# A change to a kernel

A Trainium2 kernel in Tile for eight cores. Each change is traced through the code before it is run; then its result is given, and at the end why.

## The inputs

From the reference program:

~~~python
D_MODEL = 1024
BATCH = 1
SEQ = 256
DEPTH = 2
HEAD_DIM = 64
A_HEADS = 4
MOBA_BLOCK = 256
MOBA_TOPK = 3
MOBA_Q_CHUNK = 128
B_HEADS = 8
B_KV_HEADS = 2
WINDOW = 128
C_HEADS = 4
SB_Q_BLOCK = 128
MEM_LEN = 256
X_HEADS = 4
X_HEAD_DIM = 128
D_FF = 2816
N_EXPERTS = 8
TOP_K = 2
D_FF_EXPERT = 3584
ROPE_THETA = 10000.0
EPS = 1e-6
N_BRANCH = 3
A_W = A_HEADS * HEAD_DIM
B_QW = B_HEADS * HEAD_DIM
B_KVW = B_KV_HEADS * HEAD_DIM
C_W = C_HEADS * HEAD_DIM
X_W = X_HEADS * X_HEAD_DIM
IN_W = 3 * A_W + B_QW + 2 * B_KVW + 3 * C_W + N_BRANCH * D_MODEL
N_DENSE = (DEPTH + 1) // 2
N_MOE = DEPTH // 2
kernel_name = "hybrid_moba_swa_stickbreak_gated_moe"
F32 = jnp.float32
_drawn_inputs = setup_float32
def setup_float32(seed: int = 0) -> dict:
    key = jax.random.key(0)
    ks = jax.random.split(key, 24)
    def w(k, shape, fan_in):
        return jax.random.normal(k, shape, F32) * (fan_in ** -0.5)
    def gain(k, shape):
        return 1.0 + 0.02 * jax.random.normal(k, shape, F32)
    return {
        "x": jax.random.normal(ks[0], (BATCH, SEQ, D_MODEL), F32),
        "mem": jax.random.normal(ks[1], (BATCH, MEM_LEN, D_MODEL), F32),
        "norm_mix": gain(ks[2], (DEPTH, D_MODEL)),
        "w_in": w(ks[3], (DEPTH, D_MODEL, IN_W), D_MODEL),
        "w_proj_a": w(ks[4], (DEPTH, A_W, D_MODEL), A_W),
        "w_proj_b": w(ks[5], (DEPTH, B_QW, D_MODEL), B_QW),
        "w_proj_c": w(ks[6], (DEPTH, C_W, D_MODEL), C_W),
        "w_mix_out": w(ks[7], (DEPTH, D_MODEL, D_MODEL), D_MODEL),
        "sinks": 0.5 * jax.random.normal(ks[8], (DEPTH, B_HEADS), F32),
        "norm_cross": gain(ks[9], (DEPTH, D_MODEL)),
        "norm_mem": gain(ks[10], (DEPTH, D_MODEL)),
        "w_xq": w(ks[11], (DEPTH, D_MODEL, X_W), D_MODEL),
        "w_xkv": w(ks[12], (DEPTH, D_MODEL, 2 * X_W), D_MODEL),
        "w_xo": w(ks[13], (DEPTH, X_W, D_MODEL), X_W),
        "norm_ffn": gain(ks[14], (DEPTH, D_MODEL)),
        "ffn_gate": w(ks[15], (N_DENSE, D_MODEL, D_FF), D_MODEL),
        "ffn_up": w(ks[16], (N_DENSE, D_MODEL, D_FF), D_MODEL),
        "ffn_down": w(ks[17], (N_DENSE, D_FF, D_MODEL), D_FF),
        "moe_router": w(ks[18], (N_MOE, D_MODEL, N_EXPERTS), D_MODEL),
        "moe_gate": w(ks[19], (N_MOE, N_EXPERTS, D_MODEL, D_FF_EXPERT), D_MODEL),
        "moe_up": w(ks[20], (N_MOE, N_EXPERTS, D_MODEL, D_FF_EXPERT), D_MODEL),
        "moe_down": w(ks[21], (N_MOE, N_EXPERTS, D_FF_EXPERT, D_MODEL), D_FF_EXPERT),
        "final_norm": gain(ks[22], (D_MODEL,)),
    }
def setup_float32(seed=0):
    import zlib
    import numpy as np
    out = dict(_drawn_inputs(seed))
    spreads = {}
    factors = {'sinks': 4.112,
     'norm_cross': 4.447,
     'norm_mem': 2.782,
     'final_norm': 7.996,
     'norm_ffn': 2.719}
    for name, (base, spread) in spreads.items():
        noise = np.random.default_rng([zlib.crc32(name.encode()), seed]).standard_normal(out[name].shape)
        drawn = base * np.exp(spread * noise) if base else spread * noise
        out[name] = jnp.asarray(drawn.astype(out[name].dtype))
    for name, factor in factors.items():
        out[name] = (out[name] * factor).astype(out[name].dtype)
    return out
def setup_inputs():
    return {k: jnp.asarray(v).astype(jnp.bfloat16) for k, v in setup_float32(0).items()}
~~~

## The kernel

This version passes the check below. Parts that the changes do not touch are left out, as marked.

~~~python
import numpy as np
import concourse.bass as bass
from concourse import mybir
BF = mybir.dt.bfloat16
F32 = mybir.dt.float32
F16 = mybir.dt.float16
ACT = mybir.ActivationFunctionType
OP = mybir.AluOpType
AX = mybir.AxisListType
GROUPS = [list(range(8))]
EPS = 1e-6
NEG = -1e30
def input_shard_spec():
    c8 = ("core_a", "core_b", "hbm")
    return {
        "x": (None, c8, None),
        "ffn_gate": (None, None, c8),
        "ffn_up": (None, None, c8),
        "ffn_down": (None, c8, None),
        "moe_gate": (None, c8, None, None),
        "moe_up": (None, c8, None, None),
        "moe_down": (None, c8, None, None),
    }
# ... lines 24 to 51 left out
def kernel(tc, ins, outs):
# ... lines 53 to 63 left out
    V, S, G, PE, SP = nc.vector, nc.scalar, nc.gpsimd, nc.tensor, nc.sync
    sp_pid = nc.sync.partition_id()
# ... lines 66 to 74 left out
    with ExitStack() as es:
# ... lines 76 to 79 left out
        banks = list(range(8))
        turn = [0]
        def ps(name="ps", bank=None):
            if bank is None:
                bank = banks[turn[0] % len(banks)]
                turn[0] += 1
            return pp.tile([128, 512], F32, name=name, tag="b%d" % bank)
        def wt_(shape, name, offset):
            return wp.tile(shape, BF, name=name, tag=name, offset=offset)
        loads = []
        def wdma(out, in_):
            i = SP.dma_start(out=out, in_=in_)
            if len(loads) >= 3:
                tc.add_manual_dep(i.ins, loads[-3].ins.name, mybir.DependencyInfo(mybir.DependencyClass.Sync, mybir.DependencyReason.DATA), reason="bounded queue")
            loads.append(i)
        def job(f, *a):
            f(*a)
        x_tok = ap.tile([32, 1024], BF, name="x_tok", tag="mm")
        SP.dma_start(out=x_tok[:], in_=ins["x"][0])
        ip = cp.tile([128, 256], F16, name="ip")
        SP.dma_start(out=ip[:], in_=d_ip[:])
        I16, PERM = ip[:, 0:128], ip[:, 128:256]
        A = nc.scalar
        grow = cp.tile([72, 128], BF, name="grow")
# ... lines 104 to 106 left out
        W = {}
        def alloc_layer(l):
            W["qkv", l] = wt_([128, 8, 9, 64], "wqkv%d" % l, 0)
            W["gate", l] = wt_([128, 8, 384], "wgate%d" % l, 9216)
            W["proj", l] = wt_([128, 8, 1024], "wproj%d" % l, 16384)
            W["mix", l] = wt_([128, 8, 1024], "wmix%d" % l, 32768)
            W["xq", l] = wt_([128, 8, 512], "wxq%d" % l, 49152)
            W["wo", l] = wt_([128, 4, 1024], "wo%d" % l, 57344)
            W["xkv", l] = wt_([128, 8, 2, 128], "wxkv%d" % l, 65536)
        def q_qkv(l, order):
            w = ins["w_in"][l].rearrange("(k p) n -> p k n", p=128)
            offs = [0 + sp_h2 * 64, 256 + sp_h2 * 64, 768 + sp_pid * 64, 1280 + sp_h4 * 64,
                    1536 + sp_h2 * 64, 1792 + sp_h2 * 64, 512 + sp_h2 * 64, 1408 + sp_h4 * 64,
                    2048 + sp_h2 * 64]
            for j in order:
                job(lambda j=j: wdma(W["qkv", l][:, :, j, :], w[:, :, bass.ds(offs[j], 64)]))
        def q_gate(l):
            w = ins["w_in"][l].rearrange("(k p) n -> p k n", p=128)
            for h in range(4):
                job(lambda h=h: wdma(W["gate", l][:, 2 * h:2 * h + 2], w[:, 2 * h:2 * h + 2, bass.ds(2304 + sp_pid * 384, 384)]))
        def q_rows(key, l, src, k0, kn, step):
            v = src.rearrange("(k p) n -> p k n", p=128)
            for k in range(0, kn, step):
                job(lambda k=k: wdma(W[key, l][:, k0 + k:k0 + k + step], v[:, k:k + step, :]))
        def q_proj(l):
            q_rows("proj", l, ins["w_proj_b"][l], 2, 4, 1)
            q_rows("proj", l, ins["w_proj_a"][l], 0, 2, 1)
            q_rows("proj", l, ins["w_proj_c"][l], 6, 2, 1)
        def q_mix(l):
            q_rows("mix", l, ins["w_mix_out"][l], 0, 8, 1)
        def q_xq(l):
            q_rows("xq", l, ins["w_xq"][l], 0, 8, 2)
        def q_wo(l):
            q_rows("wo", l, ins["w_xo"][l], 0, 4, 1)
        def q_xkv(l):
            src = ins["w_xkv"][l].rearrange("(k p) n -> p k n", p=128)
            for i in range(2):
                job(lambda i=i: wdma(W["xkv", l][:, :, i, :], src[:, :, bass.ds(512 * i + sp_h2 * 128, 128)]))
        alloc_layer(0)
        rp = cp.tile([128, 2, 256], F32, name="rp")
        mk = cp.tile([128, 512], BF, name="mk")
        mbt = [cp.tile([128, 386], BF, name="mb%d" % l) for l in range(2)]
        mem_tok = ap.tile([128, 2, 1024], BF, name="mem_tok", tag="rec")
        q_qkv(0, (2, 3, 4, 5, 0, 1, 6, 7, 8))
        A.dma_start(out=rp[:], in_=d_rope[:].rearrange("p (a n) -> p a n", a=2))
        for l in range(2):
            A.dma_start(out=mbt[l][:], in_=d_mb[:])
            for c in (128, 385):
                A.dma_start(out=mbt[l][:, c:c + 1], in_=ins["sinks"][l:l + 1, bass.ds(a_pid, 1)].broadcast_to((128, 1)))
        SP.dma_start(out=mk[:], in_=d_mask[bass.ds(sp_half, 1)].rearrange("a p n -> (a p) n"))
        q_gate(0)
        wdma(mem_tok[:], ins["mem"][0].rearrange("(m p) d -> p m d", p=128))
        q_proj(0)
        q_mix(0)
        q_xq(0)
        q_xkv(0)
        q_wo(0)
        wfg = wt_([128, 8, 2, 352], "wfg", 69632)
        wfd = wt_([128, 3, 1024], "wfd", 80896)
        for i, nm in enumerate(("ffn_gate", "ffn_up")):
            for h in range(2):
                job(lambda i=i, nm=nm, h=h: wdma(wfg[:, 4 * h:4 * h + 4, i, :], ins[nm][0].rearrange("(k p) n -> p k n", p=128)[:, 4 * h:4 * h + 4]))
        job(lambda: wdma(wfd[:, 0:2, :], ins["ffn_down"][0, 0:256, :].rearrange("(k p) n -> p k n", p=128)))
        job(lambda: wdma(wfd[0:96, 2, :], ins["ffn_down"][0, 256:352, :]))
        wr = cp.tile([128, 8, 8], BF, name="wr")
        job(lambda: wdma(wr[:], ins["moe_router"][0].rearrange("(k p) n -> p k n", p=128)))
        spots = [87040 + 8192 * i for i in range(5)] + [69632, 77824] + [8192 * i for i in range(8)]
        mw = {}
        def moe_alloc(i):
            c, w = i // 3, i % 3
            mw[i] = wt_([128, 4, 1024] if w == 2 else [128, 8, 512], "mw%d" % i, spots[i % 15])
        def q_moe(i):
            c, w = i // 3, i % 3
            cs = slice(c * 512, (c + 1) * 512)
            if w == 2:
                src = ins["moe_down"][0, 0, cs, :].rearrange("(k p) n -> p k n", p=128)
                for h in range(4):
                    job(lambda h=h: wdma(mw[i][:, h:h + 1], src[:, h:h + 1]))
            else:
                src = ins[("moe_gate", "moe_up")[w]][0, 0, :, cs].rearrange("(k p) n -> p k n", p=128)
                for h in range(4):
                    job(lambda h=h: wdma(mw[i][:, 2 * h:2 * h + 2], src[:, 2 * h:2 * h + 2]))
        tri = cp.tile([32, 32], F16, name="tri")
        SP.dma_start(out=tri[:], in_=d_moe[:, 0:32])
        shift = cp.tile([32, 224], F16, name="shift")
        SP.dma_start(out=shift[:], in_=d_moe[:, 32:256])
        iota = cp.tile([128, 256], F32, name="iota")
        G.iota(iota[:], pattern=[[1, 256]], base=0, channel_multiplier=0, allow_small_or_imprecise_dtypes=True)
        islot = cp.tile([128, 2], F32, name="islot")
        G.iota(islot[:], pattern=[[128, 2]], base=0, channel_multiplier=1, allow_small_or_imprecise_dtypes=True)
        ones = cp.tile([128, 128], BF, name="ones")
        V.memset(ones[:], 1.0)
        ones32 = cp.tile([128, 128], F32, name="ones32")
        V.memset(ones32[:], 1.0)
        ones16 = cp.tile([128, 128], F16, name="ones16")
        V.memset(ones16[:], 1.0)
        pw = cp.tile([128, 32], F32, name="pw")
        G.memset(pw[:], -0.5)
        obuf = cp.tile([128, 8, 2, 32], F16, name="obuf")
        G.memset(obuf[:], 0.0)
        cbuf = cp.tile([128, 8, 32], F16, name="cbuf")
# ... lines 208 to 210 left out
        gn = cp.tile([128, 9, 8], F32, name="gn")
        V.tensor_copy(gn[:].rearrange("p a b -> p (a b)"), pgn[:, 0:72])
        gains = {nm: gn[:, 2 * i:2 * i + 2, :] for i, nm in enumerate(("norm_mix", "norm_cross", "norm_mem", "norm_ffn"))}
        gfin = gn[:, 8, :]
        def exchange(dst, src, **pat):
            with tc.collective(replica_groups=GROUPS, shared_outs=[dst], sems=1) as cc:
                (r,) = cc.sems
                inc = cc.remote_dma_broadcast_einops(dst, src, remote_sem=r, **pat)
                cc.wait_inc(r, inc, acquire=[dst])
        def exchange2(d1, s1, p1, d2, s2, p2):
            with tc.collective(replica_groups=GROUPS, shared_outs=[d1, d2], sems=2) as cc:
                r1, r2 = cc.sems
                i1 = cc.remote_dma_broadcast_einops(d1, s1, remote_sem=r1, **p1)
                i2 = cc.remote_dma_broadcast_einops(d2, s2, remote_sem=r2, **p2)
                cc.wait_inc(r1, i1, acquire=[d1])
                cc.wait_inc(r2, i2, acquire=[d2])
        GATHER = dict(repeat="R p f -> S p R f")
        A2A = dict(rearrange="R p S f -> S p R f")
        def allgather(dst, src):
            exchange(dst, src, repeat="R p f -> S p R f")
        def alltoall(dst, src):
            exchange(dst, src, rearrange="R p S f -> S p R f")
        def square(xt, tag):
            sq = ap.tile([128, 8, 32], BF, name="sq" + tag, tag="sq")
            S.activation(sq[:], xt, ACT.Square)
            return sq
        def rstd_from(sq, tag, mul=1.0):
            p = ps()
            for k in range(8):
                PE.matmul(p[0:32, 0:1], sq[:, k, :], ones[:, 0:1], start=(k == 0), stop=(k == 7))
            v = ap.tile([32, 1], F32, name="v" + tag, tag="v")
            V.tensor_scalar(v[:], p[0:32, 0:1], mul / 1024, mul * EPS, OP.mult, OP.add)
            r = ap.tile([32, 1], F32, name="r" + tag, tag="r")
            G.tensor_tensor(r[:], v[:], pw[0:32, 0:1], OP.pow)
            def finish():
                dg = ap.tile([32, 32], F32, name="rd" + tag, tag="rd")
                V.tensor_scalar(dg[:], I16[0:32, 0:32], r[:], None, OP.mult)
                p2 = ps()
                PE.matmul(p2[:, 0:32], ones32[0:32, :], dg[:], start=True, stop=True)
                return p2[:, 0:32]
            return r, finish
        def norm(xt, g, out, tag):
            sq = square(xt, tag)
            xg = ap.tile([128, 8, 32], F32, name="xg" + tag, tag="xg")
            V.tensor_tensor(xg[:], xt, g.unsqueeze(2).to_broadcast([128, 8, 32]), OP.mult)
            r = rstd_from(sq, tag)[1]()
            V.tensor_tensor(out, xg[:], r.unsqueeze(1).to_broadcast([128, 8, 32]), OP.mult)
        def warm(src, n):
            p = ps("warm")
            for _ in range(n):
                PE.matmul(p[:, 0:256], I16, src, start=True, stop=True)
        def repack(h4, tag):
            hp = ap.tile([128, 8, 256], F16, name="hp" + tag, tag="hp")
            for m in range(2):
                i = V.tensor_copy(hp[:, :, m * 128:(m + 1) * 128].rearrange("p k (r t) -> p k r t", t=32),
                              h4[:, 4 * m:4 * m + 4].rearrange("p r k t -> p k r t"))
            return hp, i
        def transpose_in(tok, tag):
            p = ps()
            for k in range(8):
                PE.matmul(p[:, k * 32:(k + 1) * 32], tok[:, k * 128:(k + 1) * 128], I16[0:32, 0:32], start=True, stop=True)
            t = cp.tile([128, 8, 32], F32, name="xT" + tag, tag="xres", bufs=2)
            V.tensor_copy(t[:].rearrange("p k t -> p (k t)"), p[:, 0:256])
            return t
        def flat(t):
            return t[:].rearrange("p a b -> p (a b)")
        es.enter_context(tc.manual_schedule(engines={mybir.EngineType.PE, mybir.EngineType.Activation, mybir.EngineType.DVE}))
        x0 = transpose_in(x_tok, "x")
        h = ap.tile([128, 8, 32], F16, name="h", tag="h")
        norm(x0[:], gains["norm_mix"][:, 0, :], h[:], "m0")
        hall = ap.tile([128, 8, 8, 32], F16, name="hall", tag="hall")
        allgather(hall[:].rearrange("p r k t -> p r (k t)"), flat(h))
        warm(flat(h), 13)
        mem = {}
        kv = {}
        def mem_prep():
            mT = cp.tile([128, 8, 256], BF, name="mT")
# ... lines 288 to 293 left out
            msq = ap.tile([128, 8, 256], BF, name="msq", tag="send")
# ... lines 295 to 299 left out
            rv = ap.tile([128, 2], F32, name="rvm", tag="rvm")
            V.tensor_scalar(rv[:], pms[:, 0:2], 1.0 / 1024, EPS, OP.mult, OP.add)
            rmem = cp.tile([128, 258], F32, name="rmem")
            G.tensor_tensor(rmem[:, 256:258], rv[:], pw[:, 0:2], OP.pow)
            rdg = ap.tile([128, 2, 128], F32, name="rdg", tag="th")
# ... lines 305 to 310 left out
        def mem_split(l):
            mT = mem["T"]
            mhi = ap.tile([128, 8, 256], BF, name="mhi%d" % l, tag="mhi")
            mlo = ap.tile([128, 8, 256], BF, name="mlo%d" % l, tag="mlo")
            for k in range(8):
                g = gains["norm_mem"][:, l, k:k + 1]
                S.activation(mhi[:, k], mT[:, k], ACT.Copy, scale=g)
                V.scalar_tensor_tensor(mlo[:, k], mT[:, k], g, mhi[:, k], OP.mult, OP.subtract)
            mem["hi"], mem["lo"] = mhi, mlo
        def mem_mm(l):
            wkv = W["xkv", l]
            rmem = mem["r"]
            mhi, mlo = mem["hi"], mem["lo"]
            p = ps()
            for i, z in enumerate((mhi, mlo)):
                for k in range(8):
                    PE.matmul(p[:, 0:256], wkv[:, k, 0, :], z[:, k, :], start=(i == 0 and k == 0), stop=(i == 1 and k == 7))
            kx = cp.tile([128, 256], F32, name="kx%d" % l)
            V.tensor_tensor(kx[:], p[:, 0:256], rmem[:, 0:256], OP.mult)
            mem["kx"] = kx
        def mem_vx(l):
            wkv = W["xkv", l]
            rmem = mem["r"]
            kx, mhi, mlo = mem["kx"], mem["hi"], mem["lo"]
            vx = cp.tile([128, 2, 128], F16, name="vx%d" % l)
            p2 = ps()
            for m in range(2):
                for i, z in enumerate((mhi, mlo)):
                    for k in range(8):
                        PE.matmul(p2[:, m * 128:(m + 1) * 128], z[:, k, m * 128:(m + 1) * 128], wkv[:, k, 1, :], start=(i == 0 and k == 0), stop=(i == 1 and k == 7))
                S.activation(vx[:, m, :], p2[:, m * 128:(m + 1) * 128], ACT.Copy, scale=rmem[:, 256 + m:257 + m])
            return kx, vx
        def split_gain(xt, g, tag):
            xg = ap.tile([128, 8, 32], F32, name="xs" + tag, tag="xg")
            V.tensor_tensor(xg[:], xt[:], g.unsqueeze(2).to_broadcast([128, 8, 32]), OP.mult)
            hi = ap.tile([128, 8, 32], BF, name="xhi" + tag, tag="xhi")
            S.copy(hi[:], xg[:])
            lo = ap.tile([128, 8, 32], BF, name="xlo" + tag, tag="xlo")
            V.tensor_tensor(lo[:], xg[:], hi[:], OP.subtract)
            return xg, hi, lo
        dm = cp.tile([128, 1], F32, name="dm")
        def dummy(f, src):
            S.activation(dm[0:src.shape[0]], src, f)
        def softmax_T(p, lo, hi, keytiles, tag, bank, scale=1.0):
            n = hi - lo
            nm = ap.tile([128, 1], F32, name="nm" + tag, tag="nm" + tag)
            V.tensor_reduce(nm[:], p[:, lo:hi], AX.X, OP.max, negate=True)
            e = ap.tile([128, n], F16, name="e" + tag, tag="e" + tag)
            sm = ap.tile([128, 1], F32, name="sm" + tag, tag="sm" + tag)
            S.activation(e[:], p[:, lo:hi], ACT.Exp, bias=nm[:], scale=1.0, accum_out=sm[:])
            rv = ap.tile([128, 1], F32, name="rv" + tag, tag="rv" + tag)
            V.reciprocal(rv[:], sm[:])
            dg = ap.tile([128, 128], F16, name="dg" + tag, tag="dg" + tag)
            V.tensor_scalar(dg[:], I16, rv[:], None, OP.mult)
            for i in range(keytiles):
                PE.matmul(bank[:, i * 128:(i + 1) * 128], e[:, i * 128:(i + 1) * 128], dg[:], start=True, stop=True)
        def mixer(l, hall, xt):
            wqkv, wgate = W["qkv", l], W["gate", l]
            def hT(k):
                return hall[:, :, k, :]
            def qk(j, name):
                p = ps(name)
                for k in range(8):
                    PE.matmul(p[:, 0:256], wqkv[:, k, j:j + 2, :], hT(k), start=(k == 0), stop=(k == 7))
                return p
            qA = ap.tile([64, 128], F16, name="qA", tag="qA")
            kA = ap.tile([64, 256], F16, name="kA", tag="kA")
            qB = ap.tile([64, 256], F16, name="qB", tag="qB")
            kB = ap.tile([64, 256], F16, name="kB", tag="kB")
            qC = ap.tile([64, 128], F16, name="qC", tag="qC")
            kC = ap.tile([64, 256], F16, name="kC", tag="kC")
            vv = ap.tile([128, 2, 192], F16, name="vv", tag="vv")
            gsend = ap.tile([128, 8, 3, 32], F16, name="gsend", tag="gsend")
            pT = ap.tile([128, 7, 128], F16, name="pT", tag="pT")
            sc = ap.tile([128, 257], F32, name="sc", tag="sc")
            tgs = {}
            def gate_mm(j):
                p = ps("pg")
                for k in range(8):
                    PE.matmul(p[:, 0:256], wgate[:, k, j * 128:(j + 1) * 128], hT(k), start=(k == 0), stop=(k == 7))
                tgs[j] = p
            def gate_act(j):
                p = tgs[j]
                tgs[j] = ap.tile([128, 256], F32, name="tg", tag="tg", bufs=2)
                S.activation(tgs[j][:], p[:, 0:256], ACT.Tanh, scale=0.5)
            def gate_out(j):
                V.tensor_scalar(gsend[:, :, j, :], tgs[j][:].rearrange("p (s t) -> p s t", t=32), 0.5, 0.5, OP.mult, OP.add)
            def rope_cs(p, tag):
                cs = ap.tile([128, 2, 256], F16, name="cs" + tag, tag="cs" + tag)
                V.tensor_tensor(cs[:, 0, :], p[:, 0:256], rp[:, 0, :], OP.mult)
                V.tensor_tensor(cs[:, 1, :], p[:, 0:256], rp[:, 1, :], OP.mult)
                return cs
            def rope_mm(cs, tag):
                p2 = ps("rope" + tag)
                PE.matmul(p2[:, 0:256], I16, cs[:, 0, :], start=True, stop=False)
                PE.matmul(p2[:, 0:256], PERM, cs[:, 1, :], start=False, stop=True)
                return p2
            LB, LA, LC = ps("LB", 5), ps("LA", 6), ps("LC", 7)
# ... lines 409 to 423 left out
            th = ap.tile([128, 256], F32, name="th", tag="th")
# ... lines 425 to 429 left out
            def v_mm(m):
                for k in range(8):
                    PE.matmul(pv[:, m * 192:(m + 1) * 192], hp[:, k, m * 128:(m + 1) * 128], wqkv[:, k, 6:9, :], start=(k == 0), stop=(k == 7))
            v_mm(0)
            kp = ap.tile([128, 256], F32, name="kp", tag="kp")
# ... lines 435 to 442 left out
            def sm_max(t):
                L, lo, hi = parts[t]
                nm[t] = ap.tile([128, 1], F32, name="nm" + t, tag="nm" + t)
                V.tensor_reduce(nm[t][:], L[:, lo:hi], AX.X, OP.max, negate=True)
            def sm_exp(t):
                L, lo, hi = parts[t]
                e[t] = ap.tile([128, hi - lo], F16, name="e" + t, tag="e" + t)
                sm[t] = ap.tile([128, 1], F32, name="sm" + t, tag="sm" + t)
                S.activation(e[t][:], L[:, lo:hi], ACT.Exp, bias=nm[t][:], scale=1.0, accum_out=sm[t][:])
            def sm_diag(t):
                rv = ap.tile([128, 1], F32, name="rv" + t, tag="rv" + t)
                V.reciprocal(rv[:], sm[t][:])
                dg[t] = ap.tile([128, 128], F16, name="dg" + t, tag="dg" + t)
                V.tensor_scalar(dg[t][:], I16, rv[:], None, OP.mult)
# ... lines 457 to 470 left out
            wC = ap.tile([128, 256], F16, name="wC", tag="wC")
# ... lines 472 to 500 left out
            orec = ap.tile([128, 8, 2, 32], F16, name="orec", tag="orec")
            banks[:] = [5, 6, 7, 0, 1, 2, 3, 4]
            turn[0] = 0
            grec = ap.tile([128, 24, 32], F16, name="grec", tag="grec")
            exchange2(orec[:].rearrange("p r j t -> p r (j t)"), obuf[:].rearrange("p r j t -> p r (j t)"), A2A,
                      grec[:].rearrange("p (r j) t -> p r (j t)", r=8), gsend[:].rearrange("p s j t -> p s (j t)"), A2A)
            ac = ap.tile([128, 2, 2, 32], F16, name="ac", tag="ac")
            bt = ap.tile([128, 4, 32], F16, name="bt", tag="bt")
# ... lines 509 to 519 left out
            mm = [ap.tile([128, 256], F16, name="mm%d" % i, tag="mm%d" % i) for i in range(4)]
            m16 = ap.tile([128, 8, 32], F16, name="m16", tag="m16")
# ... lines 522 to 537 left out
            xn = cp.tile([128, 8, 32], F32, name="xm%d" % l, tag="xres", bufs=2)
            V.tensor_tensor(flat(xn), flat(xt), pm[:, 0:256], OP.add)
            return xn
        def cross(l, xt):
# ... lines 542 to 546 left out
            for i, z in enumerate((hi, lo)):
                for j in range(4):
                    for k in range(8):
                        PE.matmul(p[:, j * 32:(j + 1) * 32], wq[:, k, j * 128:(j + 1) * 128], z[:, k, :], start=(i == j == k == 0), stop=(i == 1 and k == 7), skip_group_check=True)
                if i == 0:
                    r = finish()
            rb = ap.tile([128, 32], F32, name="rb", tag="rb")
            V.tensor_copy(rb[:], r)
            qs = ap.tile([128, 4, 2, 32], F32, name="qs", tag="qs")
            V.tensor_tensor(qs[:], p[:, 0:128].rearrange("p (h t) -> p h t", h=4).unsqueeze(2).to_broadcast([128, 4, 2, 32]),
                            rb[:].unsqueeze(1).unsqueeze(1).to_broadcast([128, 4, 2, 32]), OP.mult)
            qr = ap.tile([128, 8, 32], F32, name="qr", tag="qr")
            alltoall(qr[:], qs[:].rearrange("p h r t -> p (h r) t"))
            if l == 0:
                mem_mm(0)
                kv[0] = mem_vx(0)
            kx, vx = kv[l]
            qx = ap.tile([128, 128], F32, name="qx", tag="qx")
            i = V.tensor_copy(qx[:].rearrange("p (r t) -> p r t", t=32), qr[:, bass.ds(v_half * 4, 4), :])
            hook("qr", l, i)
            L = ps("Lx")
            PE.matmul(L[:, 0:256], qx[:], kx[:], start=True, stop=True)
            t = ps("tx")
            softmax_T(L, 0, 256, 2, "x", t[:, 0:256])
            if l == 0:
                dummy(ACT.Silu, t[:, 0:1])
            pxT = ap.tile([128, 2, 128], F16, name="pxT", tag="pxT")
            V.tensor_copy(pxT[:].rearrange("p a b -> p (a b)"), t[:, 0:256])
            po = ps("pox")
            for i in range(2):
                PE.matmul(po[:, 0:128], vx[:, i, :], pxT[:, i, :], start=(i == 0), stop=(i == 1))
            V.tensor_copy(cbuf[:, bass.ds(v_half * 4, 4), :], po[:, 0:128].rearrange("p (s t) -> p s t", t=32))
            crec = ap.tile([128, 8, 32], F16, name="crec", tag="crec")
            alltoall(crec[:], cbuf[:])
            co = ap.tile([128, 4, 32], F16, name="co", tag="co")
            c2 = crec[:].rearrange("p (h r) t -> p h r t", r=2)
            i = V.tensor_tensor(co[:], c2[:, :, 0, :], c2[:, :, 1, :], OP.add)
            hook("crec", l, i)
            wo = W["wo", l]
            pm = ps("pwo")
            for j in range(8):
                for k in range(4):
                    PE.matmul(pm[:, j * 32:(j + 1) * 32], wo[:, k, j * 128:(j + 1) * 128], co[:, k, :], start=(k == 0), stop=(k == 3))
            xn = cp.tile([128, 8, 32], F32, name="xc%d" % l, tag="xres", bufs=2)
            V.tensor_tensor(flat(xn), flat(xt), pm[:, 0:256], OP.add)
            return xn
        def reduce_add(send, xt, name):
            rec = ap.tile([128, 8, 256], F16, name="rec", tag="rec")
            alltoall(rec[:], send[:].rearrange("p s j t -> p s (j t)"))
            if name == "xf0":
                mem_split(1)
                mem_mm(1)
            p = ps("pr")
            for r in range(8):
                PE.matmul(p[:, 0:256], I16, rec[:, r, :], start=(r == 0), stop=(r == 7))
            xn = cp.tile([128, 8, 32], F32, name=name, tag="xres", bufs=2)
            i = V.tensor_tensor(flat(xn), flat(xt), p[:, 0:256], OP.add)
            hook("rec", name, i)
            return xn
        def ffn(xt):
            hf = ap.tile([128, 8, 32], F16, name="hf", tag="h")
            norm(xt[:], gains["norm_ffn"][:, 0, :], hf[:], "f0")
            fa = ap.tile([128, 8, 8, 32], F16, name="fa", tag="hall")
            allgather(fa[:].rearrange("p r k t -> p r (k t)"), flat(hf))
            warm(flat(hf), 13)
            hid = ap.tile([128, 3, 256], F16, name="hid", tag="mm")
            for f in range(3):
                n = 128 if f < 2 else 96
                p = ps("pf")
                for u in range(2):
                    for k in range(8):
# ... lines 618 to 620 left out
                sl = ap.tile([128, 256], F32, name="sl", tag="tg", bufs=2)
                S.activation(sl[0:n], p[0:n, 0:256], ACT.Silu)
                V.tensor_tensor(hid[0:n, f, :], sl[0:n], p[0:n, 256:512], OP.mult)
            dummy(ACT.Exp, hid[0:96, 2, 0:1])
            send = ap.tile([128, 8, 8, 32], F16, name="send", tag="send")
            for jj in range(4):
                p = ps("pd")
                for i in range(2):
                    j = jj * 2 + i
                    for f in range(3):
                        n = 128 if f < 2 else 96
                        PE.matmul(p[:, i * 256:(i + 1) * 256], wfd[0:n, f, j * 128:(j + 1) * 128], hid[0:n, f, :], start=(f == 0), stop=(f == 2))
                dst = send[:, :, jj * 2:jj * 2 + 2, :].rearrange("p s j t -> p j s t")
                src = p[:, 0:512].rearrange("p (j s t) -> p j s t", j=2, t=32)
                if jj % 2 == 0:
                    V.tensor_copy(dst, src)
                else:
                    S.copy(dst, src)
            return reduce_add(send, xt, "xf0")
        def moe(xt):
            pf = [ps("pf%d" % i, bank=i) for i in range(3)]
            for t in pf:
                V.memset(t[:], 0.0)
            banks[:] = [3, 4, 5, 6, 7]
            sq = square(xt[:], "f1")
            xg, hi, lo = split_gain(xt, gains["norm_ffn"][:, 1, :], "f1")
            rt2, finish = rstd_from(sq, "f1")
            pr = ps("prt")
            for i, z in enumerate((hi, lo)):
                for k in range(8):
                    PE.matmul(pr[0:32, 0:8], z[:, k, :], wr[:, k, :], start=(i == 0 and k == 0), stop=(i == 1 and k == 7))
            r = finish()
            hf = ap.tile([128, 8, 32], F16, name="hfm", tag="h")
            V.tensor_tensor(hf[:], xg[:], r.unsqueeze(1).to_broadcast([128, 8, 32]), OP.mult)
            fa = ap.tile([128, 8, 8, 32], F16, name="fam", tag="hall")
            lg = ap.tile([32, 8], F32, name="lg", tag="lg")
            V.tensor_copy(lg[:], pr[0:32, 0:8])
            mx = ap.tile([32, 8], F32, name="mx", tag="mx")
            V.max(mx[:], lg[:])
            df = ap.tile([32, 1], F32, name="df", tag="df")
            V.tensor_scalar(df[:], mx[:, 0:1], mx[:, 1:2], rt2[:], OP.subtract, OP.mult)
            th = ap.tile([32, 1], F32, name="th2", tag="th2")
            S.activation(th[:], df[:], ACT.Tanh, scale=0.5)
            is1 = ap.tile([32, 8], F32, name="is1", tag="is1")
            V.tensor_scalar(is1[:], lg[:], mx[:, 0:1], -0.5, OP.is_ge, OP.add)
            V.tensor_scalar(is1[:], is1[:], th[:], 0.5, OP.mult, OP.add)
            wt = ap.tile([32, 8], F32, name="wt", tag="wt")
            V.scalar_tensor_tensor(wt[:], lg[:], mx[:, 1:2], is1[:], OP.is_ge, OP.mult)
            wrec = ap.tile([32, 8], F32, name="wrec", tag="wrec")
            dummy(ACT.Silu, th[:])
            exchange2(fa[:].rearrange("p r k t -> p r (k t)"), flat(hf), GATHER, wrec[:].unsqueeze(2), wt[:].unsqueeze(2), A2A)
            warm(flat(hf), 13)
            hp, i = repack(fa, "f1")
            hook("fam", 1, i)
            htok = ap.tile([128, 2, 1024], BF, name="htok", tag="mhi")
            for m in range(2):
                for q in range(2):
                    p = ps("ptk")
                    for k in range(4):
                        PE.matmul(p[:, k * 128:(k + 1) * 128], hp[:, 4 * q + k, m * 128:(m + 1) * 128], I16, start=True, stop=True)
                    dst = htok[:, m, q * 512:(q + 1) * 512]
                    if q:
                        S.copy(dst, p[:])
                    else:
                        V.tensor_copy(dst, p[:])
            acc = [ps("acc%d" % i, bank=4 + i) for i in range(4)]
            banks[:] = [3]
            sel = ap.tile([32, 8], F32, name="sel", tag="sel")
            V.tensor_scalar(sel[:], wrec[:], 0.0, None, OP.is_gt)
            cum = ap.tile([32, 8], F32, name="cum", tag="cum")
            V.tensor_tensor_scan(cum[:], sel[:], sel[:], 0.0, OP.add, OP.bypass)
            tot = ap.tile([32, 1], F16, name="tot", tag="tot")
# ... lines 693 to 696 left out
            nt = ap.tile([1, 1], mybir.dt.int32, name="nt", tag="nt")
            V.tensor_scalar(nt[:], pc[0:1, 4:5], 1.0, None, OP.max)
            off = ap.tile([32, 8], F32, name="off", tag="off")
            V.scalar_tensor_tensor(off[:], sel[:], -999.0, cum[:], OP.mult, OP.add)
            pos = ap.tile([32, 8], F16, name="pos", tag="pos")
# ... lines 702 to 704 left out
            n = PE.value_load(nt[0:1, 0:1], min_val=1, max_val=256)
            sreg = PE.shape_register(0)
            PE.move_shape([sreg], [((1, n),)])
            psl = ap.tile([128, 2], F32, name="psl", tag="psl")
            V.tensor_copy(psl[:], pc[:, 8:10])
            P = ap.tile([128, 2, 256], BF, name="P", tag="th")
            for m in range(2):
                V.tensor_scalar(P[:, m, :], iota[:], psl[:, m:m + 1], None, OP.is_equal)
            X = ap.tile([128, 8, 256], BF, name="X", tag="mlo")
            for q in range(4):
                for i in range(2):
                    k = 2 * q + i
                    for m in range(2):
                        PE.matmul(acc[q][:, i * 256:(i + 1) * 256], htok[:, m, k * 128:(k + 1) * 128], P[:, m, :], start=(m == 0), stop=(m == 1))
                dst = X[:, 2 * q:2 * q + 2, :].rearrange("p a b -> p (a b)")
                if q % 2:
                    S.copy(dst, acc[q][:])
                else:
                    V.tensor_copy(dst, acc[q][:])
            def sh(a):
                return a.shape_from_register(sreg)
            def spread(v, name):
                d = ap.tile([32, 8, 32], F16, name="d" + name, tag="dgw")
                V.tensor_tensor(d[:], I16[0:32, 0:32].unsqueeze(1).to_broadcast([32, 8, 32]), v[:].unsqueeze(2).to_broadcast([32, 8, 32]), OP.mult)
                p = ps("p" + name)
                PE.matmul(p[:, 0:256], ones16[0:32, :], d[:], start=True, stop=True)
                t = ap.tile([128, 256], F32, name=name, tag={"wb": "qs", "pb": "qr"}[name])
                S.copy(t[:], p[:, 0:256])
                return t
            PT = ap.tile([128, 2, 256], F16, name="PT", tag="pT")
            hids = {}
            def up(c, f):
                if f == 0:
                    hids[c] = ap.tile([128, 4, 256], BF, name="hidm", tag="hidm", bufs=2)
                p = pf[(4 * c + f) % 3]
                for ui in range(2):
                    for k in range(8):
                        PE.matmul(sh(p[:, ui * 256:(ui + 1) * 256]), mw[3 * c + ui][:, k, f * 128:(f + 1) * 128], sh(X[:, k, :]), start=(k == 0), stop=(k == 7))
                sl = ap.tile([128, 256], F32, name="sl", tag="tg", bufs=2)
                S.activation(sl[:], p[:, 0:256], ACT.Silu)
                V.tensor_tensor(hids[c][:, f, :], sl[:], p[:, 256:512], OP.mult)
            def down(c, f):
                for j in range(8):
                    PE.matmul(sh(acc[j // 2][:, (j % 2) * 256:(j % 2) * 256 + 256]), mw[3 * c + 2][:, f, j * 128:(j + 1) * 128], sh(hids[c][:, f, :]),
                              start=(c == 0 and f == 0 and j % 2 == 0), stop=(c == 6 and f == 3), skip_group_check=True)
            for F in range(30):
                if F < 28:
# ... lines 752 to 759 left out
                    pb = spread(pos, "pb")
                    for q in range(2):
                        V.scalar_tensor_tensor(PT[:, q, :], pb[:], islot[:, q:q + 1], wb[:], OP.is_equal, OP.mult)
                if F >= 2:
                    down((F - 2) // 4, (F - 2) % 4)
                    if F % 4 == 1 and F // 4 * 3 - 1 + 15 < 21:
                        moe_alloc(F // 4 * 3 - 1 + 15)
                        q_moe(F // 4 * 3 - 1 + 15)
            y = ap.tile([128, 8, 256], F16, name="y", tag="hp")
            for q in range(4):
                dst = y[:, 2 * q:2 * q + 2, :].rearrange("p a b -> p (a b)")
                if q % 2:
                    S.copy(dst, acc[q][:])
                else:
                    V.tensor_copy(dst, acc[q][:])
            banks[:] = list(range(8))
            yt = ap.tile([128, 2, 1024], F16, name="yt", tag="mhi")
            for q in range(2):
                for m in range(2):
                    p = ps("pyt")
                    for k in range(4):
                        PE.matmul(p[:, k * 128:(k + 1) * 128], y[:, 4 * q + k, m * 128:(m + 1) * 128], I16, start=True, stop=True)
                    dst = yt[:, m, q * 512:(q + 1) * 512]
                    if m:
                        S.copy(dst, p[:])
                    else:
                        V.tensor_copy(dst, p[:])
            send = ap.tile([128, 8, 8, 32], F16, name="sendm", tag="send")
            for jj in range(4):
# ... lines 789 to 797 left out
                else:
                    V.tensor_copy(dst, src)
            return reduce_add(send, xt, "xf1")
        def moes(*ids):
            for i in ids:
                moe_alloc(i)
                q_moe(i)
        def hook(name, l, inst):
            pass
# ... lines 807 to 810 left out
        q_xkv(1)
        q_qkv(1, (2, 3, 4, 5, 0, 1, 6, 7, 8))
        q_gate(1)
        q_proj(1)
        q_mix(1)
        q_xq(1)
        q_wo(1)
# ... lines 818 to 820 left out
        h1 = ap.tile([128, 8, 32], F16, name="h1", tag="h")
        norm(xt[:], gains["norm_mix"][:, 1, :], h1[:], "m1")
        hall1 = ap.tile([128, 8, 8, 32], F16, name="hall1", tag="hall")
        allgather(hall1[:].rearrange("p r k t -> p r (k t)"), flat(h1))
        kv[1] = mem_vx(1)
        xt = mixer(1, hall1, xt)
        moes(7, 8, 9, 10, 11, 12)
# ... lines 828 to 830 left out
        yf = ap.tile([128, 8, 32], F16, name="yf", tag="zm")
# ... lines 832 to 836 left out
        ob = ap.tile([128, 256], BF, name="ob", tag="h")
        V.tensor_copy(ob[:], p[:, 0:256])
        oall = ap.tile([128, 8, 256], BF, name="oall", tag="rec")
        allgather(oall[:], ob[:])
        for j in range(4):
            SP.dma_start(out=outs[0][0].rearrange("(r t) (j d) -> j t r d", r=8, j=4)[j], in_=oall[32 * j:32 * j + 32])
~~~

## The check

Each version is built for the chip and then run in the instruction-level simulator with its race detector on. The run must end, and the outputs must be finite and agree with the reference within bounds. A version can fail by a data race, a semaphore race, a deadlock, NaN or inf, wrong values, a read of memory that it has not written, or a refusal by the build. The simulator fills memory that was never written with NaN and refuses most reads of bytes that still belong to an earlier tile. Tile gives a tile its slot at its first write; tiles of one tag take their slots in the order in which the code first writes them, while other ready work may be reordered; a deadlock over slots is found when the kernel is built.

## Change 1, to the kernel above

~~~diff
--- before.py
+++ after.py
@@ -122,22 +122,32 @@
                 job(lambda j=j: wdma(W["qkv", l][:, :, j, :], w[:, :, bass.ds(offs[j], 64)]))
         def q_gate(l):
             w = ins["w_in"][l].rearrange("(k p) n -> p k n", p=128)
-            for h in range(4):
-                job(lambda h=h: wdma(W["gate", l][:, 2 * h:2 * h + 2], w[:, 2 * h:2 * h + 2, bass.ds(2304 + sp_pid * 384, 384)]))
+            for h in range(2):
+                job(lambda h=h: wdma(W["gate", l][:, 4 * h:4 * h + 4], w[:, 4 * h:4 * h + 4, bass.ds(2304 + sp_pid * 384, 384)]))
+        COLS = (slice(0, 384), slice(384, 768), slice(768, 1024))
         def q_rows(key, l, src, k0, kn, step):
             v = src.rearrange("(k p) n -> p k n", p=128)
             for k in range(0, kn, step):
-                job(lambda k=k: wdma(W[key, l][:, k0 + k:k0 + k + step], v[:, k:k + step, :]))
-        def q_proj(l):
-            q_rows("proj", l, ins["w_proj_b"][l], 2, 4, 1)
+                wdma(W[key, l][:, k0 + k:k0 + k + step, :], v[:, k:k + step, :])
+        def q_cols(tile_, src, k0, kn):
+            v = src.rearrange("(k p) n -> p k n", p=128)
+            for c in COLS:
+                wdma(tile_[:, k0:k0 + kn, c], v[:, 0:kn, c])
+        def q_proja(l):
             q_rows("proj", l, ins["w_proj_a"][l], 0, 2, 1)
+        def q_projcb(l):
             q_rows("proj", l, ins["w_proj_c"][l], 6, 2, 1)
+            q_cols(W["proj", l], ins["w_proj_b"][l], 2, 4)
         def q_mix(l):
-            q_rows("mix", l, ins["w_mix_out"][l], 0, 8, 1)
+            for h in range(2):
+                q_cols(W["mix", l], ins["w_mix_out"][l][512 * h:512 * h + 512], 4 * h, 4)
+        def q_k332(tile_, v):
+            for k, n in ((0, 3), (3, 3), (6, 2)):
+                wdma(tile_[:, k:k + n], v[:, k:k + n])
         def q_xq(l):
-            q_rows("xq", l, ins["w_xq"][l], 0, 8, 2)
+            q_k332(W["xq", l], ins["w_xq"][l].rearrange("(k p) n -> p k n", p=128))
         def q_wo(l):
-            q_rows("wo", l, ins["w_xo"][l], 0, 4, 1)
+            q_cols(W["wo", l], ins["w_xo"][l], 0, 4)
         def q_xkv(l):
             src = ins["w_xkv"][l].rearrange("(k p) n -> p k n", p=128)
             for i in range(2):
@@ -147,6 +157,7 @@
         mk = cp.tile([128, 512], BF, name="mk")
         mbt = [cp.tile([128, 386], BF, name="mb%d" % l) for l in range(2)]
         mem_tok = ap.tile([128, 2, 1024], BF, name="mem_tok", tag="rec")
+        q_proja(0)
         q_qkv(0, (2, 3, 4, 5, 0, 1, 6, 7, 8))
         A.dma_start(out=rp[:], in_=d_rope[:].rearrange("p (a n) -> p a n", a=2))
         for l in range(2):
@@ -156,7 +167,7 @@
         SP.dma_start(out=mk[:], in_=d_mask[bass.ds(sp_half, 1)].rearrange("a p n -> (a p) n"))
         q_gate(0)
         wdma(mem_tok[:], ins["mem"][0].rearrange("(m p) d -> p m d", p=128))
-        q_proj(0)
+        q_projcb(0)
         q_mix(0)
         q_xq(0)
         q_xkv(0)
@@ -180,12 +191,11 @@
             cs = slice(c * 512, (c + 1) * 512)
             if w == 2:
                 src = ins["moe_down"][0, 0, cs, :].rearrange("(k p) n -> p k n", p=128)
-                for h in range(4):
-                    job(lambda h=h: wdma(mw[i][:, h:h + 1], src[:, h:h + 1]))
+                for c in COLS:
+                    wdma(mw[i][:, :, c], src[:, :, c])
             else:
                 src = ins[("moe_gate", "moe_up")[w]][0, 0, :, cs].rearrange("(k p) n -> p k n", p=128)
-                for h in range(4):
-                    job(lambda h=h: wdma(mw[i][:, 2 * h:2 * h + 2], src[:, 2 * h:2 * h + 2]))
+                q_k332(mw[i], src)
         tri = cp.tile([32, 32], F16, name="tri")
         SP.dma_start(out=tri[:], in_=d_moe[:, 0:32])
         shift = cp.tile([32, 224], F16, name="shift")
@@ -331,7 +341,7 @@
         def mem_vx(l):
             wkv = W["xkv", l]
             rmem = mem["r"]
-            kx, mhi, mlo = mem["kx"], mem["hi"], mem["lo"]
+            mhi, mlo = mem["hi"], mem["lo"]
             vx = cp.tile([128, 2, 128], F16, name="vx%d" % l)
             p2 = ps()
             for m in range(2):
@@ -339,7 +349,7 @@
                     for k in range(8):
                         PE.matmul(p2[:, m * 128:(m + 1) * 128], z[:, k, m * 128:(m + 1) * 128], wkv[:, k, 1, :], start=(i == 0 and k == 0), stop=(i == 1 and k == 7))
                 S.activation(vx[:, m, :], p2[:, m * 128:(m + 1) * 128], ACT.Copy, scale=rmem[:, 256 + m:257 + m])
-            return kx, vx
+            return vx
         def split_gain(xt, g, tag):
             xg = ap.tile([128, 8, 32], F32, name="xs" + tag, tag="xg")
             V.tensor_tensor(xg[:], xt[:], g.unsqueeze(2).to_broadcast([128, 8, 32]), OP.mult)
@@ -364,6 +374,7 @@
             V.tensor_scalar(dg[:], I16, rv[:], None, OP.mult)
             for i in range(keytiles):
                 PE.matmul(bank[:, i * 128:(i + 1) * 128], e[:, i * 128:(i + 1) * 128], dg[:], start=True, stop=True)
+            return dg
         def mixer(l, hall, xt):
             wqkv, wgate = W["qkv", l], W["gate", l]
             def hT(k):
@@ -559,17 +570,19 @@
             alltoall(qr[:], qs[:].rearrange("p h r t -> p (h r) t"))
             if l == 0:
                 mem_mm(0)
-                kv[0] = mem_vx(0)
-            kx, vx = kv[l]
+            kx = mem["kx"]
             qx = ap.tile([128, 128], F32, name="qx", tag="qx")
             i = V.tensor_copy(qx[:].rearrange("p (r t) -> p r t", t=32), qr[:, bass.ds(v_half * 4, 4), :])
             hook("qr", l, i)
             L = ps("Lx")
             PE.matmul(L[:, 0:256], qx[:], kx[:], start=True, stop=True)
             t = ps("tx")
-            softmax_T(L, 0, 256, 2, "x", t[:, 0:256])
             if l == 0:
-                dummy(ACT.Silu, t[:, 0:1])
+                kv[0] = mem_vx(0)
+            vx = kv[l]
+            dgx = softmax_T(L, 0, 256, 2, "x", t[:, 0:256])
+            if l == 0:
+                dummy(ACT.Silu, dgx[:, 0:1])
             pxT = ap.tile([128, 2, 128], F16, name="pxT", tag="pxT")
             V.tensor_copy(pxT[:].rearrange("p a b -> p (a b)"), t[:, 0:256])
             po = ps("pox")
@@ -623,15 +636,18 @@
                 V.tensor_tensor(hid[0:n, f, :], sl[0:n], p[0:n, 256:512], OP.mult)
             dummy(ACT.Exp, hid[0:96, 2, 0:1])
             send = ap.tile([128, 8, 8, 32], F16, name="send", tag="send")
+            pd = [ps("pd") for _ in range(4)]
+            def fdown(f, js):
+                n = 128 if f < 2 else 96
+                for j in js:
+                    PE.matmul(pd[j // 2][:, (j % 2) * 256:(j % 2) * 256 + 256], wfd[0:n, f, j * 128:(j + 1) * 128], hid[0:n, f, :],
+                              start=(f == 0 and j % 2 == 0), stop=(f == 2), skip_group_check=True)
+            fdown(0, range(8))
+            fdown(1, range(8))
             for jj in range(4):
-                p = ps("pd")
-                for i in range(2):
-                    j = jj * 2 + i
-                    for f in range(3):
-                        n = 128 if f < 2 else 96
-                        PE.matmul(p[:, i * 256:(i + 1) * 256], wfd[0:n, f, j * 128:(j + 1) * 128], hid[0:n, f, :], start=(f == 0), stop=(f == 2))
+                fdown(2, (2 * jj, 2 * jj + 1))
                 dst = send[:, :, jj * 2:jj * 2 + 2, :].rearrange("p s j t -> p j s t")
-                src = p[:, 0:512].rearrange("p (j s t) -> p j s t", j=2, t=32)
+                src = pd[jj][:, 0:512].rearrange("p (j s t) -> p j s t", j=2, t=32)
                 if jj % 2 == 0:
                     V.tensor_copy(dst, src)
                 else:
@@ -639,9 +655,8 @@
             return reduce_add(send, xt, "xf0")
         def moe(xt):
             pf = [ps("pf%d" % i, bank=i) for i in range(3)]
-            for t in pf:
-                V.memset(t[:], 0.0)
             banks[:] = [3, 4, 5, 6, 7]
+            turn[0] = 0
             sq = square(xt[:], "f1")
             xg, hi, lo = split_gain(xt, gains["norm_ffn"][:, 1, :], "f1")
             rt2, finish = rstd_from(sq, "f1")
@@ -669,21 +684,22 @@
             wrec = ap.tile([32, 8], F32, name="wrec", tag="wrec")
             dummy(ACT.Silu, th[:])
             exchange2(fa[:].rearrange("p r k t -> p r (k t)"), flat(hf), GATHER, wrec[:].unsqueeze(2), wt[:].unsqueeze(2), A2A)
+            for i in range(3):
+                if i == 2:
+                    S.activation(pf[i][:], rp[:].rearrange("p a n -> p (a n)"), ACT.Copy, scale=0.0)
+                else:
+                    V.memset(pf[i][:], 0.0)
             warm(flat(hf), 13)
+            acc = [ps("acc%d" % i, bank=4 + i) for i in range(4)]
             hp, i = repack(fa, "f1")
             hook("fam", 1, i)
             htok = ap.tile([128, 2, 1024], BF, name="htok", tag="mhi")
             for m in range(2):
                 for q in range(2):
-                    p = ps("ptk")
+                    p = acc[2 * m + q]
                     for k in range(4):
                         PE.matmul(p[:, k * 128:(k + 1) * 128], hp[:, 4 * q + k, m * 128:(m + 1) * 128], I16, start=True, stop=True)
-                    dst = htok[:, m, q * 512:(q + 1) * 512]
-                    if q:
-                        S.copy(dst, p[:])
-                    else:
-                        V.tensor_copy(dst, p[:])
-            acc = [ps("acc%d" % i, bank=4 + i) for i in range(4)]
+                    S.copy(htok[:, m, q * 512:(q + 1) * 512], p[:])
             banks[:] = [3]
             sel = ap.tile([32, 8], F32, name="sel", tag="sel")
             V.tensor_scalar(sel[:], wrec[:], 0.0, None, OP.is_gt)
@@ -710,19 +726,20 @@
             P = ap.tile([128, 2, 256], BF, name="P", tag="th")
             for m in range(2):
                 V.tensor_scalar(P[:, m, :], iota[:], psl[:, m:m + 1], None, OP.is_equal)
+            def sh(a):
+                return a.shape_from_register(sreg)
             X = ap.tile([128, 8, 256], BF, name="X", tag="mlo")
             for q in range(4):
                 for i in range(2):
                     k = 2 * q + i
                     for m in range(2):
-                        PE.matmul(acc[q][:, i * 256:(i + 1) * 256], htok[:, m, k * 128:(k + 1) * 128], P[:, m, :], start=(m == 0), stop=(m == 1))
+                        PE.matmul(sh(acc[q][:, i * 256:(i + 1) * 256]), htok[:, m, k * 128:(k + 1) * 128], sh(P[:, m, :]),
+                                  start=(i == m == 0), stop=(i == m == 1), skip_group_check=True)
                 dst = X[:, 2 * q:2 * q + 2, :].rearrange("p a b -> p (a b)")
                 if q % 2:
                     S.copy(dst, acc[q][:])
                 else:
                     V.tensor_copy(dst, acc[q][:])
-            def sh(a):
-                return a.shape_from_register(sreg)
             def spread(v, name):
                 d = ap.tile([32, 8, 32], F16, name="d" + name, tag="dgw")
                 V.tensor_tensor(d[:], I16[0:32, 0:32].unsqueeze(1).to_broadcast([32, 8, 32]), v[:].unsqueeze(2).to_broadcast([32, 8, 32]), OP.mult)
@@ -743,8 +760,8 @@
                 sl = ap.tile([128, 256], F32, name="sl", tag="tg", bufs=2)
                 S.activation(sl[:], p[:, 0:256], ACT.Silu)
                 V.tensor_tensor(hids[c][:, f, :], sl[:], p[:, 256:512], OP.mult)
-            def down(c, f):
-                for j in range(8):
+            def down(c, f, js=range(8)):
+                for j in js:
                     PE.matmul(sh(acc[j // 2][:, (j % 2) * 256:(j % 2) * 256 + 256]), mw[3 * c + 2][:, f, j * 128:(j + 1) * 128], sh(hids[c][:, f, :]),
                               start=(c == 0 and f == 0 and j % 2 == 0), stop=(c == 6 and f == 3), skip_group_check=True)
             for F in range(30):
@@ -760,13 +777,15 @@
                     pb = spread(pos, "pb")
                     for q in range(2):
                         V.scalar_tensor_tensor(PT[:, q, :], pb[:], islot[:, q:q + 1], wb[:], OP.is_equal, OP.mult)
-                if F >= 2:
+                if 2 <= F < 26:
                     down((F - 2) // 4, (F - 2) % 4)
                     if F % 4 == 1 and F // 4 * 3 - 1 + 15 < 21:
                         moe_alloc(F // 4 * 3 - 1 + 15)
                         q_moe(F // 4 * 3 - 1 + 15)
             y = ap.tile([128, 8, 256], F16, name="y", tag="hp")
             for q in range(4):
+                for f in range(4):
+                    down(6, f, (2 * q, 2 * q + 1))
                 dst = y[:, 2 * q:2 * q + 2, :].rearrange("p a b -> p (a b)")
                 if q % 2:
                     S.copy(dst, acc[q][:])
@@ -811,7 +830,8 @@
         q_xkv(1)
         q_qkv(1, (2, 3, 4, 5, 0, 1, 6, 7, 8))
         q_gate(1)
-        q_proj(1)
+        q_proja(1)
+        q_projcb(1)
         q_mix(1)
         q_xq(1)
         q_wo(1)
@@ -839,4 +859,4 @@
         oall = ap.tile([128, 8, 256], BF, name="oall", tag="rec")
         allgather(oall[:], ob[:])
         for j in range(4):
-            SP.dma_start(out=outs[0][0].rearrange("(r t) (j d) -> j t r d", r=8, j=4)[j], in_=oall[32 * j:32 * j + 32])
+            (SP, nc.scalar)[j % 2].dma_start(out=outs[0][0].rearrange("(r t) (j d) -> j t r d", r=8, j=4)[j], in_=oall[32 * j:32 * j + 32])
~~~

### Trace

1. Inventory, in diff order.
   - Loads: gate goes from 4 transfers to 2. `COLS` arrives, `q_rows` calls `wdma` directly, and `q_cols`/`q_k332` and a loop over `COLS` in `q_moe` re-cut proj_b, mix, wo, xq and the MoE weights.
   - `q_proja(0)` moves ahead of `q_qkv`, and `q_projcb` takes the old `q_proj` place.
   - `mem_vx` returns only `vx`; `kx` comes from `mem["kx"]`.
   - `softmax_T` returns `dg`.
   - cross: `mem_vx(0)` runs after the `L` matmul, and the Silu dummy reads `dgx`.
   - ffn: four `pd` banks, with f as the outer loop.
   - moe: `turn[0] = 0`; the `pf` zeroing is later, with `pf[2]` zeroed by ACT from `rp`; `acc` is allocated earlier and holds the token transposes; X matmuls take `sh()`; the last four down steps are regrouped per bank.
   - Output DMAs alternate SP and ACT.

2. Do the re-cut loads still cover every byte? `COLS` has widths 384+384+256 = 1024. mix: h=0 writes k 0..3 from rows 0..511, and h=1 writes k 4..7 from rows 512..1023. proj: a fills k 0,1; b fills 2..5 from 512 rows; c fills 6,7. wo fills k 0..3. `q_k332` gives 0..2, 3..5, 6..7, which is 8 for xq and for each gate/up MoE tile. Gate: h=0 gives 0..3 and h=1 gives 4..7. In `q_moe`, `for c in COLS` rebinds `c`, but `cs` and `src` were already computed. Each destination element is named once, on 128 partitions. Coverage is complete.

3. Can the load order now stall? `alloc_layer(0)` precedes `q_proja(0)`, so `W["proj", 0]` exists. `loads[-3]` always names an earlier transfer, so those edges point backwards. Layer 1 tiles reuse the offsets in the order xkv, qkv, gate, proj, mix, xq, wo. The xkv(1) load waits for `mem_vx(0)` on PE, which needs xkv(0) and, by PE order, `L`. Layer 0 weights, `wfg`, `wfd` and `wr` are all written earlier in the code, so nothing before `mem_vx(0)` needs a load behind xkv(1). No cycle appears in the printed lines.

4. Which `kx` does each layer read? cross(0) runs `mem_mm(0)`, which sets `mem["kx"]`, then reads it. `reduce_add` for "xf0" runs `mem_mm(1)`, replacing it with `kx1` before layer 1. `kv[1] = mem_vx(1)` now holds `vx`, matching `vx = kv[l]`. For l=0, `kv[0]` is set before `vx = kv[l]`. Part of cross is left out; the printed names agree.

5. Do banks clash in cross(0)? From mem_mm on, the `ps` sequence is mem_mm, Lx, tx, p2, pox, pwo: six consecutive turns over eight banks, so all differ. `t` is obtained before p2 but first written after it, on another tag. ACT runs the two `vx` copies, which wait only on PE matmuls already issued, and then Exp. `dgx[:, 0:1]` is F16 [128,1] in SBUF, written by `V.tensor_scalar(dg[:], ...)`, so the dummy is legal and defined.

6. ffn accumulation: is a partial sum lost with two outputs per bank? For `pd[0]`, j=0 f=0 has start and clears the bits over the whole bank. j=1 f=0 has no start, meets clear bits in columns 256..511 and overwrites. f=1 and f=2 add to both. The Trainium skill's PSUM page says `first_mm` clears bits over the whole 2 KiB bank and leaves data alone, and allows exactly this idiom for disjoint columns. The last pair j=6,7 in `pd[3]` is the same. f=2 uses K=96 on both operands. Copies of `pd[jj]` follow its f=2 matmuls, and PE moves to another bank. The sums are intact.

7. moe banks at the start: with `turn` 0 over [3,4,5,6,7], `rstd_from` takes 3, `pr` 4, `finish` 5 and warm 6. `pf` stays on tags b0..b2, untouched until its zeroing. `acc[0]` (bank 4) waits for the `lg` copy, `acc[1]` (bank 5) for `hf`, and `acc[2]` (bank 6) for the warm matmuls, all earlier in program order. `acc[3]` on bank 7 has no user in moe before it. No slot deadlock.

8. Is `pf` wholly defined? Banks 0 and 1 get `V.memset`; bank 2 gets `ACT.Copy, scale=0.0` of `rp`, 2×256 = 512 fp32 columns. `rp` is filled by `A.dma_start(out=rp[:]...)` with the rope table and already consumed by the mixer as finite data. An fp32 ACT write to PSUM is legal. `up` then writes n columns with start, and reads of the rest give zero.

9. `acc` as transpose target: m=0 uses `acc[0]`,`acc[1]`; m=1 uses `acc[2]`,`acc[3]`. Four 128-column matmuls fill all 512 columns. The later starts clear only bits, so earlier columns keep data. `S.copy` evacuates each bank into `htok`, and X's overwrite of the same bank is a same-tile dependency that Tile orders.

10. X with n columns: suspected accumulation and undefined tails.
    - For q=0, `start=(i == m == 0)` holds only at i=0,m=0. (0,1) adds; (1,0) meets cleared bits at 256..256+n-1 and overwrites; (1,1) adds. Correct for q=3 too.
    - The copy reads `acc[q][:]`, including columns n..255 and 256+n..511. Those hold the transposes of step 9: finite, same tile.
    - `X` tails are read only through `sh(X[:, k, :])`, so `up` never sees them.
    - `sh` is now defined before use, and `sreg` is set by `PE.move_shape` above. The operand shapes are the [128,256] slices that `up` uses.

11. Do stale tails reach the output? `down` starts with c=0,f=0,even j and writes n columns per half. The `y` copy takes all 512, so y tails hold transposed token values instead of zeros. They become rows n..255 of `yt`. `PT` is `is_equal` times `wb`; no selected token has a slot at n or beyond, and `wb` is zero for unselected ones. Finite times zero adds nothing. The combine's matmuls are left out, but `PT` is the matrix built for it.

12. Down regrouping: F=2 gives down(0,0), F=13 gives down(2,3), F=25 gives down(5,3). Then q=0..3 runs down(6, 0..3) for j pairs (0,1),(2,3),(4,5),(6,7): 8×4 = 32 matmuls, none missing. `hids[6]` is taken at F=24, after down(4,3) at F=21 freed its slot of two; `hids[5]` is last read at F=25. The in-loop loads behind `down` fire at F=5 (17) and F=9 (20), both below 26. Copying `acc[q]` overlaps PE only on another bank.

13. Output DMAs: each j writes a distinct 256-column group of DRAM, from partitions 32j..32j+31. SP and ACT may both issue plain HWDGE DMAs, and `oall` is acquired by `allgather` before either reads it. Disjoint writes need no mutual order.

14. Weighing: no fault was found. The riskiest new access is the full-bank read of `acc[q]` after only n columns of X were written. The transposes `PE.matmul(p[:, k * 128:(k + 1) * 128], ...)` into the same `acc` tile define those bytes, and the zeros of `PT` remove them later. The forecast is a pass; the residual risk lies in the left-out lines around `pc` and the combine.

Verdict before the run: it passes the check (chance of passing: 85 in 100).

### Result

The version passed the check.

## Why change 1 passed

A near version read memory that it had not written, or went out of bounds:

~~~text
concourse.bass_interp.WorkerFailure: Worker process crashed during simulation: 1 (exit code 1), 2 (exit code 1), 3 (exit code 1), 4 (exit code 1), 5 (exit code 1), 6 (exit code 1), 7 (exit code 1), 8 (exit code 1)
Worker 1 raised RuntimeError: Attempt to read data for psum tensor pf0_1927 (id: 96) accessed memory that's potentially conflicting with
- ptk_1846 (line 86, id: 91)
(The other workers' errors are in this exception's `raised`, and on stderr.)
~~~

From that version to this one:

~~~diff
--- before.py
+++ after.py
@@ -655,6 +655,6 @@
             return reduce_add(send, xt, "xf0")
         def moe(xt):
-            acc = [ps("acc%d" % i, bank=4 + i) for i in range(4)]
-            banks[:] = [0, 1, 2, 3]
+            pf = [ps("pf%d" % i, bank=i) for i in range(3)]
+            banks[:] = [3, 4, 5, 6, 7]
             turn[0] = 0
             sq = square(xt[:], "f1")
@@ -685,10 +685,11 @@
             dummy(ACT.Silu, th[:])
             exchange2(fa[:].rearrange("p r k t -> p r (k t)"), flat(hf), GATHER, wrec[:].unsqueeze(2), wt[:].unsqueeze(2), A2A)
-            for i in range(4):
-                if i % 2:
-                    S.activation(acc[i][:], rp[:].rearrange("p a n -> p (a n)"), ACT.Copy, scale=0.0)
+            for i in range(3):
+                if i == 2:
+                    S.activation(pf[i][:], rp[:].rearrange("p a n -> p (a n)"), ACT.Copy, scale=0.0)
                 else:
-                    V.memset(acc[i][:], 0.0)
+                    V.memset(pf[i][:], 0.0)
             warm(flat(hf), 13)
+            acc = [ps("acc%d" % i, bank=4 + i) for i in range(4)]
             hp, i = repack(fa, "f1")
             hook("fam", 1, i)
@@ -696,5 +697,5 @@
             for m in range(2):
                 for q in range(2):
-                    p = ps("ptk")
+                    p = acc[2 * m + q]
                     for k in range(4):
                         PE.matmul(p[:, k * 128:(k + 1) * 128], hp[:, 4 * q + k, m * 128:(m + 1) * 128], I16, start=True, stop=True)
@@ -740,5 +741,4 @@
                 else:
                     V.tensor_copy(dst, acc[q][:])
-            pf = [ps("pf%d" % i, bank=i) for i in range(3)]
             def spread(v, name):
                 d = ap.tile([32, 8, 32], F16, name="d" + name, tag="dgw")
~~~

The change could most easily have broken where whole-bank reads follow writes of only n columns. `up` writes through `sh(p[:, ui * 256:(ui + 1) * 256])`, yet `S.activation(sl[:], p[:, 0:256], ACT.Silu)` and the multiply by `p[:, 256:512]` read all 512 columns. X and `down` do the same on `acc`.

In the near version `pf` was obtained after the X loop and never zeroed, while `ptk` used banks 0 to 3. Its message names `pf0_1927` against `ptk_1846`: bytes of `pf0` past n still belonged to the transposes. The reader is likely one of the two reads in `up`, since the message names no instruction.

The passing version takes `pf` on banks 0 to 2 before `banks[:] = [3, 4, 5, 6, 7]`, so rotating tiles in `moe` stay off them until `banks[:] = list(range(8))`, after the last `up`. It zeroes all 512 columns by `V.memset(pf[i][:], 0.0)` or the scaled copy of `rp`. The transposes go into `acc[2 * m + q]`, so they fill each whole `acc` bank under the same tile that X and `down` later write in part and the copies read in full.

The deciding rule is the check's stated one: most reads of bytes that still belong to an earlier tile are refused. The near run's message shows it in force.

The trace in hindsight. Steps 8 and 10 decided it. The first fills all 512 columns of each `pf` bank; the second finds the `acc` tails already written by the transposes under the same tile.

Step 14 calls the `acc` read the riskiest, whereas the near version's message names `pf0`. Step 8 had closed that one.

Step 11 rests partly on left-out lines: the computation of `pc` and `pos`, the construction of `wb` and the combine. Step 12 relies on the left-out loop lines for taking `hids[6]` at F=24. Step 4 noted that part of `cross` is unseen. The pass settles these for the simulator and the checked input; on the chip they are not run.

To carry over. When matmuls write a register-sized part of a PSUM tile and a later instruction reads the whole tile, check that an earlier write under the same tile covers the rest. Recheck this whenever zero fills or bank assignments move.
